# A change to a kernel

A Trainium2 kernel in raw Bass. Each change is traced through the code before it is run; then its result is given, and at the end why.

## The inputs

From the reference program:

~~~python
D_MODEL = 1024
BATCH = 1
SEQ = 1024
DEPTH = 1
SB_HEADS = 8
SB_HEAD_DIM = 64
SB_WIDTH = SB_HEADS * SB_HEAD_DIM
SB_BLOCK = 128
ML_HEADS = 4
ML_HEAD_DIM = 128
ML_WIDTH = ML_HEADS * ML_HEAD_DIM
ML_CHUNK = 64
CONV_WIDTH = 4
PEER_HEADS = 8
PEER_N_KEYS = 128
PEER_N_EXPERTS = PEER_N_KEYS * PEER_N_KEYS
PEER_QUERY_DIM = 256
PEER_HALF = PEER_QUERY_DIM // 2
PEER_TOPK = 16
PEER_TOKEN_BLOCK = 128
RMS_EPS = 1e-6
O_SB = 3 * SB_WIDTH
O_MLQK = O_SB + 2 * ML_WIDTH
O_MLV = O_MLQK + ML_WIDTH
O_MLO = O_MLV + ML_WIDTH
O_MLIF = O_MLO + 2 * ML_HEADS
IN_COLS = O_MLIF + 2 * D_MODEL
kernel_name = 'hybrid_sba_mlstm_peer'
_drawn_inputs = setup_inputs
def setup_inputs(seed: int = 0) -> dict:
    key = jax.random.key(seed)
    ks = jax.random.split(key, 18)
    f32 = jnp.float32
    nrm = lambda k, shape: jax.random.normal(k, shape, f32)
    return {
        'x': nrm(ks[0], (BATCH, SEQ, D_MODEL)),
        'norm_mix_w': 1.0 + 0.02 * nrm(ks[1], (DEPTH, D_MODEL)),
        'w_in': nrm(ks[2], (DEPTH, D_MODEL, IN_COLS)) * D_MODEL ** -0.5,
        'conv_w': nrm(ks[3], (DEPTH, CONV_WIDTH, 2 * ML_WIDTH)) * CONV_WIDTH ** -0.5,
        'conv_b': 0.02 * nrm(ks[4], (DEPTH, 2 * ML_WIDTH)),
        'b_igate': 0.1 * nrm(ks[5], (DEPTH, ML_HEADS)),
        'b_fgate': 3.0 + 3.0 * jax.random.uniform(ks[6], (DEPTH, ML_HEADS), f32),
        'mlstm_norm_w': 1.0 + 0.02 * nrm(ks[7], (DEPTH, ML_WIDTH)),
        'w_branch_sb': nrm(ks[8], (DEPTH, SB_WIDTH, D_MODEL)) * SB_WIDTH ** -0.5,
        'w_branch_ml': nrm(ks[9], (DEPTH, ML_WIDTH, D_MODEL)) * ML_WIDTH ** -0.5,
        'w_out': nrm(ks[10], (DEPTH, D_MODEL, D_MODEL)) * D_MODEL ** -0.5,
        'norm_ffn_w': 1.0 + 0.02 * nrm(ks[11], (DEPTH, D_MODEL)),
        'peer_w_query': nrm(ks[12], (DEPTH, D_MODEL, PEER_HEADS * PEER_QUERY_DIM)) * D_MODEL ** -0.5,
        'peer_keys1': nrm(ks[13], (DEPTH, PEER_HEADS, PEER_N_KEYS, PEER_HALF)) * PEER_HALF ** -0.5,
        'peer_keys2': nrm(ks[14], (DEPTH, PEER_HEADS, PEER_N_KEYS, PEER_HALF)) * PEER_HALF ** -0.5,
        'peer_u': nrm(ks[15], (DEPTH, PEER_N_EXPERTS, D_MODEL)) * D_MODEL ** -0.5,
        'peer_v': 0.5 * nrm(ks[16], (DEPTH, PEER_N_EXPERTS, D_MODEL)),
        'norm_final_w': 1.0 + 0.02 * nrm(ks[17], (D_MODEL,)),
    }
def setup_inputs(seed=0):
    import zlib
    import numpy as np
    out = dict(_drawn_inputs(seed))
    spreads = {}
    factors = {'conv_b': 3.329, 'b_igate': 8.0, 'mlstm_norm_w': 3.095, 'norm_final_w': 2.878}
    for name, (base, spread) in spreads.items():
        noise = np.random.default_rng([zlib.crc32(name.encode()), seed]).standard_normal(out[name].shape)
        drawn = base * np.exp(spread * noise) if base else spread * noise
        out[name] = __import__('jax').numpy.asarray(drawn.astype(out[name].dtype))
    for name, factor in factors.items():
        out[name] = (out[name] * factor).astype(out[name].dtype)
    return out
~~~

## The kernel

This version passes the check below. Parts that the changes do not touch are left out, as marked.

~~~python
import itertools
from contextlib import ExitStack
import numpy as np
import concourse.bass as bass
from concourse import mybir
F32 = mybir.dt.float32
I32 = mybir.dt.int32
U32 = mybir.dt.uint32
ALU = mybir.AluOpType
ACT = mybir.ActivationFunctionType
AX = mybir.AxisListType
P = 128
T = 1024
D = 1024
KD = D // P
TT = T // P
NCH = 512
# ... lines 18 to 22 left out
PH, NKEYS, TOPK = 8, 128, 16
NSEL = PH * TOPK
QT = 2 * PH
# ... lines 26 to 31 left out
NT = 2
N = NT * P
NB = TT // NT
# ... lines 35 to 49 left out
def build(nc, xT, x, vecs, w_feat, w_if, w_tok, w_merge, w_out, w_query, keysT, uv, rows, out):
    ctx = ExitStack()
    with ctx:
        def sem(name):
            return ctx.enter_context(nc.semaphore(name))
        def sb(name, shape, dt=F32):
            return ctx.enter_context(nc.sbuf_tensor(name, shape, dt))
# ... lines 57 to 61 left out
        ident = sb("ident", [P, P])
# ... lines 63 to 69 left out
        vals_sb = sb("vals_sb", [P, TT, SB_HEADS * SB_DIM])
        cmat = sb("cmat", [P, ML_HEADS, ML_DIM + 1])
        nvec = sb("nvec", [P, ML_HEADS, 36])
        tails = sb("tails", [P, N_CONV, CONV - 1])
        mcol = sb("mcol", [ML_HEADS, NB + 1])
# ... lines 75 to 80 stand in the diff
        A_MLK = A_MLQ + 4 * N
        A_MLV = A_MLK + 4 * N
        A_MG = A_MLV + 4 * N
        A_EXT = A_MG + KD * N
        A_REM = A_MLQ
# ... lines 86 to 100 left out
        mgT = cut(A_MG, KD * N).rearrange("p (k t) -> p k t", k=KD)
        hnT = mgT
# ... lines 103 to 125 left out
        HR = 3
        PP = NSEL // 2
        HP = P // 2
        rowsb = sb("rowsb", [P, RS, 2 * D])
        def early_out(n):
            return rowsb[:, 3 + n // 2, n % 2 * D:(n % 2 + 1) * D]
        def early_query(n):
            return rowsb[:, RS - 1, n * D:(n + 1) * D]
# ... lines 134 to 142 left out
        wide = sc[:, :, :].rearrange("p q k -> p (q k)")
        odd = sb("odd", [P, QT * NKEYS])[:, :]
# ... lines 145 to 156 left out
        hnrow = sb("hnrow", [P, HR, D])
        fnorm = sb("fnorm", [P, D])
        acc7 = sb("acc7", [P, D])
        zrow = hnrow[:, (TT + 1) % HR, :]
# ... lines 161 to 169 left out
        def hrow(b, t):
            if b == 0:
                return keys_sb[:, :, (NT + t) * N:(NT + t + 1) * N]
            if (b, t) in H_VALS:
                return vals_sb[:, TT - 2:TT, :].rearrange("p t (a c) -> p (t a) c", c=HQ)
            return ht[:, t, :].rearrange("p (a c) -> p a c", c=HQ)
        def quarters(ap):
            return ap.rearrange("p (a c) -> p a c", c=HQ)
        H_HERE = (0, NB - 1)
        H_VALS = ((1, 0),)
        H_AWAY = [i for i in range(TT) if i // NT not in H_HERE and (i // NT, i % NT) not in H_VALS]
        def sc_tile(i):
            flat = odd if i % NT == 1 else wide
            return (flat.rearrange("p (q k) -> p q k", k=NKEYS), flat.rearrange("p (h c) -> p h c", h=PH),
                    flat.rearrange("p (n a) -> p n a", a=TOPK))
        X = ps("mixp", [P, 4, NCH])
        yacc = ps("yacc", [P, 2, D])
        def B(n):
            return X[:, n, :] if n < 4 else yacc[:, n // 2 - 2, n % 2 * NCH:(n % 2 + 1) * NCH]
        consts_set, vec_loaded, wif_loaded = sem("consts_set"), sem("vec_loaded"), sem("wif_loaded")
        N_CONST = 17
        x_done = [sem(f"x_done{b}") for b in range(8)]
# ... lines 192 to 197 stand in the diff
        th_ready, rem_ready, wts_ready = sem("th_ready"), sem("rem_ready"), sem("wts_ready")
        neg_ready, ln_ready, m_ready, em_ready, exp_step = (sem(n) for n in (
            "neg_ready", "ln_ready", "m_ready", "em_ready", "exp_step"))
        conv_done, silu_th, qk_ready = sem("conv_done"), sem("silu_th"), sem("qk_ready")
        ex_ready, vw_ready, c_ready = sem("ex_ready"), sem("vw_ready"), sem("c_ready")
        q_ready, qs_ready, rinv_ready, yml_ready = sem("q_ready"), sem("qs_ready"), sem("rinv_ready"), sem("yml_ready")
        kept, mgs_ready, mg_ready = sem("kept"), sem("mgs_ready"), sem("mg_ready")
        xrow_loaded, nrow_loaded = [sem(f"xrow_loaded{t}") for t in range(NT)], sem("nrow_loaded")
        ssq_ready, std_ready, hn_ready = sem("ssq_ready"), sem("std_ready"), sem("hn_ready")
        h_stored = [sem(f"h_stored{i}") for i in range(TT)]
        kT_loaded = [sem(f"kT_loaded{u}") for u in range(2)]
        mix_step, act_step = sem("mix_step"), sem("act_step")
        io_set, first_ready = sem("io_set"), sem("first_ready")
        k_step, experts_ready, gexp_done, gate_step = (sem(n) for n in ("k_step", "experts_ready", "gexp_done", "gate_step"))
        row_loaded = [sem(f"row_loaded{s}") for s in range(RS)]
        h7_loaded, f7_loaded = sem("h7_loaded"), sem("f7_loaded")
        dot_done, gelu_done, wg_done, diag_done, v_done = (sem(n) for n in (
            "dot_done", "gelu_done", "wg_done", "diag_done", "v_done"))
        z7_ready, half_ready = sem("z7_ready"), sem("half_ready")
        y7_part, far_ready, sum7_ready = sem("y7_part"), sem("far_ready"), sem("sum7_ready")
        y7_ready, ss7_ready, std7_ready, rs7_ready, o7_ready, o7_stored = (sem(n) for n in (
# ... lines 219 to 239 left out
        taken, done = [0] * 8, [0] * 8
        def put(key, bank, signals=1):
            place[key] = (bank, taken[bank], done[bank], signals)
            taken[bank] += 1
            done[bank] += signals
        for b in range(NB):
# ... lines 246 to 260 left out
            put(("if", b, 0), 0)
            put(("acol", b), 0)
            for n in range(N_CONV):
                put(("mlqk", b, n), 1 + n % 3)
            put(("mlv", b, 0), 0, 0)
            put(("mlv", b, 1), 3, 4)
            for h in range(ML_HEADS):
                put(("mw", b, h), 1)
                put(("s", b, h), 0)
                put(("nd", b, h), 1, 2)
                if b < NB - 1:
                    put(("kc", b, h), 0, 2)
            for k, (name, n) in enumerate(BULK):
                put((name, b, n), 3 if name == "bsb" else 4 if b == 0 and k % 2 == 1 else 2)
            put(("rb", b, 0), 0)
            put(("rb", b, 1), 1)
# ... lines 277 to 283 stand in the diff
            for g in range(4):
                if (b, g) == (0, 0):
                    put(("q0", 0), 4, 2)
                    put(("sc0", 0), 5)
                    put(("q0", 1), 6, 2)
                    put(("qry", 0, 0, 1), 1, 2)
                else:
                    for f in range(2):
                        put(("qry", b, g, f), 2 * (g % 2) + f, 4 * f)
                for t in range(NT):
                    put(("sc", b, g, t), 2 * (g % 2) + t)
        def bank(key):
            return place[key][0]
        def ready(eng, key, part=None):
            q = place[key]
            eng.wait_ge(x_done[q[0]], q[2] + (q[3] if part is None else part))
        def emptied(eng, key):
            eng.wait_ge(x_taken[place[key][0]], place[key][1] + 1)
        def vacant(eng, key):
            if place[key][1] > 0:
                eng.wait_ge(x_taken[place[key][0]], place[key][1])
# ... lines 305 to 319 left out
        N_MIX, N_OUT, N_HN, N_QRY = len(BULK) + 5, KD + 1, 3, len(QRY) + 3
# ... lines 321 to 359 left out
        N_FIRST = N_NORM + N_PROJ1 + N_PROJ2 + N_MIX + 1
        TOP_EACH, BLOCK_END = 9, 44
# ... lines 362 to 408 left out
        N_HEAD = N_FIRST + 4
        N_REST = N_QRY - 5
        for s in range(N_REST):
            steps[s][0] = 1
        for b in range(1, NB):
            lo = N_REST - 3 if b == 1 else NT * (b - 1) * PP - PP + BLOCK_END
# ... lines 415 to 426 left out
        with nc.Block() as block:
            @block.sync
            def _(sp):
# ... lines 430 to 432 left out
                def load_unit(g):
# ... lines 434 to 461 left out
                    else:
                        k0, g0 = 2 * (k % 4), k // 4
                        ins = sp.dma_start(two, w_query[:, k0:k0 + 2, g0 * NCH:(g0 + 1) * NCH])
                    ins.then_inc(w_loaded[u], 16)
                def refill(b, unit):
                    g = RING_AT[b, unit] + WR
                    if g < len(RING):
                        key, part = unit_key(b, unit)
                        ready(sp, key, part)
                        load_unit(g)
                def mix(b):
                    if b == 0:
                        for t in range(NT):
                            sp.dma_start(xr[:, t, :], x[t * P:(t + 1) * P, :]).then_inc(x_loaded[t], 16)
                        sp.dma_start(vec[:, :], vecs).then_inc(vec_loaded, 16)
                        sp.dma_start(xn, xT.rearrange("(k p) t -> p k t", p=P)[:, :, 0:N]).then_inc(xT_loaded, 16)
                        for n in range(WR):
                            load_unit(n)
# ... lines 480 to 485 stand in the diff
                    for k in range(N_PROJ1):
                        if k < len(PROJ1):
                            refill(b, PROJ1[k])
                        yield
# ... lines 490 to 495 left out
                    for k in range(N_MIX):
# ... lines 497 to 500 left out
                        if b == 0 and 4 <= k < 4 + KD:
                            sp.dma_start(early_out(k - 4), w_out[:, k - 4, :]).then_inc(outw_loaded, 16)
                        if b == 0 and 4 + KD <= k < 6 + KD:
                            n = k - 4 - KD
                            sp.dma_start(early_query(n).rearrange("p (n c) -> p n c", n=4), head_query(n)).then_inc(firstq_loaded, 16)
# ... lines 506 to 519 left out
                later = [mix(b) for b in range(NB)]
# ... lines 521 to 526 left out
                sp.wait_ge(o7_ready, TT)
                sp.dma_start(out[(TT - 1) * P:TT * P, 0:NCH], zrow[:, 0:NCH]).then_inc(o7_stored, 16)
                sp.wait_ge(half_ready, 1)
                sp.dma_start(out[(TT - 1) * P:TT * P, NCH:D], zrow[:, NCH:D]).then_inc(o7_stored, 16)
                sp.wait_ge(o7_stored, (TT + 1) * 16)
            @block.tensor
            def _(pe):
# ... lines 534 to 538 left out
                def full(b, unit, at, src):
                    w = weights(b, unit)
                    key, part = unit_key(b, unit)
# ... lines 542 to 548 left out
                    last.then_inc(x_done[bank(key)], 1)
                def by_token(b, unit):
                    name, n = unit
                    w = weights(b, unit)
                    for t in range(NT):
                        key = (name, b, t)
                        if n == 0:
                            vacant(pe, key)
                        for c in range(2):
                            last = pe.matmul(B(bank(key)), xn[:, 2 * n + c, t * P:(t + 1) * P],
                                             w[:, c * NCH:(c + 1) * NCH], start=n == 0 and c == 0, stop=n == 3 and c == 1)
                    last.then_inc(x_done[bank(key)], 1)
                def query(b, unit):
                    g, m = divmod(unit[1], 4)
                    w = weights(b, unit)
                    for f in range(4):
                        key = ("qry", b, g, f // 2)
                        at = f % 2 * N
                        if m == 0 and f % 2 == 0:
                            vacant(pe, key)
                        for c in range(2):
                            last = pe.matmul(B(bank(key))[:, at:at + N], w[:, c * NCH + f * P:c * NCH + (f + 1) * P],
# ... lines 571 to 587 stand in the diff
                        key = ("hT", b, t, c)
                        vacant(pe, key)
                        for j in range(4):
# ... lines 591 to 610 stand in the diff
                    key = ("qry", 0, 0, 1)
                    if m == 0:
                        vacant(pe, key)
                    for f in range(2):
                        for c in range(4):
                            last = pe.matmul(B(bank(key))[:, f * N:(f + 1) * N], w[:, (2 * c + f) * P:(2 * c + f + 1) * P],
                                             hnT[:, 4 * m + c, :], start=m == 0 and c == 0 and f == 0,
                                             stop=m == 1 and c == 3 and f == 1)
                    last.then_inc(x_done[bank(key)], 1)
                def output(b, unit):
# ... lines 621 to 629 left out
                    last.then_inc(x_done[bank(key)], 1)
                def branch(b, unit, src):
                    w = weights(b, unit)
                    key, part = unit_key(b, unit)
# ... lines 634 to 639 left out
                    last.then_inc(x_done[bank(key)], 1)
                def mix(b):
                    t0 = NT * b
                    for k in range(N_NORM):
# ... lines 644 to 650 left out
                        elif k == 1:
                            for c in range(4):
# ... lines 653 to 658 left out
                                last.then_inc(x_done[c], 1)
# ... lines 660 to 670 left out
                    def logits(v, g):
                        hp, il = queries[v]
                        n = min(NCH, (t0 + il + 1) * P - g * NCH)
                        for h in range(2):
# ... lines 675 to 677 left out
                            pe.matmul(B(at)[:, 0:n], sbq[own, hp, il * P:(il + 1) * P],
                                      keys_sb[own, hp, g * NCH:g * NCH + n], start=True, stop=True).then_inc(x_done[at], 1)
# ... lines 680 to 746 left out
                    for k in range(N_MIX):
# ... lines 748 to 753 left out
                        if h < ML_HEADS and s == 0:
# ... lines 755 to 758 left out
                            last.then_inc(x_done[1], 1)
                            vacant(pe, ("s", b, h))
                            pe.matmul(X[:, 0, 0:N], mlk[:, h, 0:P], mlq[:, h, :], start=True, stop=True)
                            pe.matmul(X[:, 0, N:N + P], mlk[:, h, P:N], mlq[:, h, P:N], start=True,
                                      stop=True).then_inc(x_done[0], 1)
                        if h < ML_HEADS and s == 2:
# ... lines 765 to 772 left out
                            pe.matmul(X[:, 1, P:N], vtok(h, 1), ex[:, N:N + P], start=False, stop=True).then_inc(x_done[1], 1)
                            if b < NB - 1:
# ... lines 775 to 777 left out
                                last.then_inc(x_done[0], 1)
# ... lines 779 to 784 left out
                        if h < ML_HEADS and s == 3:
# ... lines 786 to 789 left out
                            pe.matmul(X[0:36, 1, 0:N], pick[:, 4 - h:40 - h], sqb, start=True, stop=True).then_inc(x_done[1], 1)
                            if b < NB - 1:
# ... lines 792 to 794 left out
                                last.then_inc(x_done[0], 1)
                        if k == AT_ROWS + 2:
                            pe.wait_ge(rinv_ready, b + 1)
                            for r in range(2):
                                vacant(pe, ("rb", b, r))
                                for f in range(2):
                                    last = pe.matmul(X[:, r, f * N:(f + 1) * N], sel[:, 2 * r + f, :], arow, start=True, stop=True)
                                last.then_inc(x_done[r], 1)
                        if AT_BML <= k < AT_BML + 4:
                            if k == AT_BML:
                                pe.wait_ge(yml_ready, (b + 1) * ML_HEADS)
                            branch(b, BRML[k - AT_BML], mlq)
                        yield
# ... lines 808 to 819 stand in the diff
                        at = bank(("sc0", 0))
                        for f in range(2):
                            last = pe.matmul(B(at)[:, f * P:(f + 1) * P], qT[:, f, 0:P], kTc[:, 0, f * P:(f + 1) * P],
# ... lines 823 to 832 stand in the diff
                            pe.wait_ge(mg_ready, KD * b + k + 1)
                            output(b, OUTP[k])
                        yield
                    for k in range(N_HN if b > 0 else 0):
                        if k == 1:
                            for t in range(NT):
                                turn_rows(b, t)
                        yield
                    for k in range(2 if b == 0 else 0, N_QRY):
                        if k == 0:
                            for t in range(NT):
                                for c in range(2):
                                    emptied(pe, ("hT", b, t, c))
# ... lines 846 to 850 left out
                        if k >= 4 and k % 4 == 0:
# ... lines 852 to 859 left out
                            for t in range(NT):
# ... lines 861 to 865 left out
                                last.then_inc(x_done[bank(key)], 1)
                        yield
                def add_rows(i, p):
                    if (i, p) == (0, 0):
                        for n in range(4, 8):
                            pe.wait_ge(x_taken[n], taken[n])
# ... lines 872 to 895 left out
                later = [mix(b) for b in range(NB)]
# ... lines 897 to 965 left out
            def _(act):
                marks = [0]
                def mark(ins):
                    ins.then_inc(act_step, 1)
                    marks[0] += 1
                def settle():
                    act.wait_ge(act_step, marks[0])
                def keep(key, to, src, fn=ACT.Copy, **kw):
                    ready(act, key)
                    act.activation(to, src, fn, **kw).then_inc(x_taken[bank(key)], 1)
# ... lines 976 to 988 left out
                def mix(b):
                    t0 = NT * b
                    for k in range(N_NORM):
# ... lines 992 to 998 left out
                        if k == 2:
# ... lines 1000 to 1004 left out
                            for c in range(KD if b > 0 else 0):
                                key = ("xt", b, c // 2)
                                ready(act, key)
                                ins = act.activation(xn[:, c, :], B(bank(key))[:, c % 2 * N:(c % 2 + 1) * N], ACT.Copy,
                                                     scale=vec[:, V_NORM1 + c:V_NORM1 + c + 1])
# ... lines 1010 to 1052 left out
                    def proj2(k):
# ... lines 1054 to 1064 left out
                        if 2 <= k < 2 + N_CONV:
# ... lines 1066 to 1074 left out
                            ins = act.activation((mlq if n < 4 else mlk)[:, n % 4, :], B(bank(key))[:, 0:N], ACT.Identity,
                                                 scale=vec[:, at:at + 1], bias=vec[:, at + 1:at + 2])
# ... lines 1077 to 1080 left out
                            ins.then_inc(x_taken[bank(key)], 1)
                        if 4 <= k < 4 + N_CONV:
# ... lines 1083 to 1087 left out
                            act.activation(th[:, n % 2, :], src[:, n % 4, :], ACT.Tanh, scale=0.5).then_inc(silu_th, 1)
# ... lines 1089 to 1108 left out
                    for k in range(N_MIX):
# ... lines 1110 to 1125 left out
                        if h < ML_HEADS and s == 1:
                            emptied(act, ("mw", b, h))
                            act.activation(ex[:, 0:NEX], ex[:, 0:NEX], ACT.Exp, scale=-1.0).then_inc(ex_ready, 1)
                        if h < ML_HEADS and s == 3:
                            ready(act, ("nd", b, h), 1)
                            act.activation(sqb, X[:, 1, 0:N], ACT.Square)
                            act.activation(mlq[:, h, :], X[:, 1, 0:N], ACT.Copy).then_inc(kept, 1)
                            if b < NB - 1:
                                ready(act, ("kc", b, h), 1)
                                act.activation(ktok[:, 0:N], X[:, 0, 0:N], ACT.Copy).then_inc(kept, 1)
                        if k == len(BULK):
                            if b < 2:
                                for t in range(NT):
                                    act.dma_start(hrow(b, t), quarters(x[(t0 + t) * P:(t0 + t + 1) * P, :])).then_inc(xrow_loaded[t], 16)
# ... lines 1140 to 1142 left out
                        if k == AT_ROWS:
                            act.wait_ge(q_ready, b + 1)
                            act.activation(arow, arow, ACT.Sqrt, scale=4.0).then_inc(qs_ready, 1)
                        yield
                    def square_row(t):
                        emptied(act, ("o", b, 2 * t + 1))
                        act.activation(quarters(hnrow[:, (t0 + t) % HR, :]), hrow(b, t), ACT.Square,
                                       accum_out=ssq[:, t:t + 1]).then_inc(ssq_ready, 1)
# ... lines 1151 to 1156 stand in the diff
                        act.activation(ss7[:, 1:2], eps[:, 0:1], ACT.Sqrt)
# ... lines 1158 to 1177 stand in the diff
                            act.wait_ge(yml_ready, ML_HEADS * (b + 1))
                            act.dma_start(nrow, rows[0:1, :].broadcast_to([P, D])).then_inc(nrow_loaded, 16)
                        if k == 2:
                            act.wait_ge(mg_ready, KD * (b + 1))
                            for g in range(2):
                                load_keys(g)
                        yield
                    for k in range(N_HN if b > 0 else 0):
                        for t in range(NT):
                            if k == 0:
                                emptied(act, ("o", b, 2 * t + 1))
                                if t0 + t in H_AWAY:
                                    act.dma_start(h_dram[(t0 + t) * P:(t0 + t + 1) * P, :], ht[:, t, :]
                                                  ).then_inc(h_stored[t0 + t], 16)
                                act.wait_ge(dot_done, (t0 - 1) * NSEL)
# ... lines 1193 to 1196 left out
                        if k == 0:
                            act.wait_ge(ssq_ready, t0 + NT)
# ... lines 1199 to 1201 left out
                    for k in range(2 if b == 0 else 0, N_QRY):
# ... lines 1203 to 1209 left out
                        if k >= 4 and k % 4 == 0:
                            g = k // 4 - 1
                            ready(act, ("qry", b, g, 1))
                            for f in range(1 if (b, g) == (0, 0) else 0, 2):
                                key = ("qry", b, g, f)
                                keep(key, qT[:, 2 * f:2 * f + 2, :], B(bank(key)).rearrange("p (c t) -> p c t", c=2))
                        if k >= 5 and k % 4 == 1:
                            g = k // 4 - 1
                            for t in range(NT):
                                key = ("sc", b, g, t)
                                if t == 0:
                                    if b > 0:
# ... lines 1222 to 1230 stand in the diff
                    if (i, first) == (0, 0):
                        act.wait_ge(first_ready, 1)
                    else:
                        act.wait_ge(experts_ready, 4 * i + (first + count) // 2)
                    act.activation(gate[:, i % 2, own], gate_raw[:, own], ACT.Exp).then_inc(gexp_done, 1)
# ... lines 1236 to 1239 left out
                def spread(i, p):
# ... lines 1241 to 1249 left out
                    for k in (2 * p, 2 * p + 1):
                        s = k % RS
                        act.activation(wg[:, s:s + 1], gmt[:, s:s + 1], ACT.Copy,
                                       scale=gate[:, i % 2, k:k + 1]).then_inc(wg_done, 1)
# ... lines 1254 to 1258 left out
                def last_weights():
                    for j in range(2):
# ... lines 1261 to 1265 left out
                        act.activation(wg[:, s:s + 1], gmt[:, s:s + 1], ACT.Copy,
                                       scale=gate[:, (TT - 1) % 2, k:k + 1]).then_inc(wg_done, 1)
                        act.wait_ge(wg_done, (TT - 1) * NSEL + k + 1)
                        act.activation(diag[:, s, :], ident7[:, :], ACT.Copy, scale=wg[:, s:s + 1]).then_inc(diag_done, 1)
# ... lines 1270 to 1277 left out
                def norm(i):
                    act.wait_ge(y7_ready, 2 * (i + 1))
                    act.activation(wide[:, 0:D], acc7[:, :], ACT.Square, accum_out=ss7[:, 0:1]).then_inc(ss7_ready, 1)
                    act.wait_ge(ss7_ready, i + 1)
                    act.activation(ss7[:, 1:2], ss7[:, 0:1], ACT.Sqrt, scale=1.0 / D, bias=eps[:, 0:1]).then_inc(std7_ready, 1)
                act.wait_ge(consts_set, 1)
                act.activation(ss7[:, 1:2], eps[:, 0:1], ACT.Sqrt)
                later = [mix(b) for b in range(NB)]
# ... lines 1286 to 1329 left out
            def _(dve):
                marks = [0]
                def mark(ins):
                    ins.then_inc(mix_step, 1)
                    marks[0] += 1
                def settle():
                    dve.wait_ge(mix_step, marks[0])
                def mix(b):
                    t0 = NT * b
# ... lines 1339 to 1385 left out
                    def conv(n):
# ... lines 1387 to 1389 left out
                        for lag in range(CONV - 1, 0, -1):
                            at = V_CONV + n * (CONV + 1) + CONV - 1 - lag
                            lo = lag if b == 0 else 0
                            ins = dve.scalar_tensor_tensor(dst[:, lo:N], pre[:, n % 2, 4 - lag + lo:4 - lag + N], vec[:, at:at + 1],
# ... lines 1394 to 1450 left out
                    def merge_sb(n):
# ... lines 1452 to 1455 left out
                        ins = dve.scalar_tensor_tensor(mgT[:, n, :], sgt[:, n % 2, :], 1.0, X[:, 3, at:at + N], ALU.add, ALU.mult)
# ... lines 1457 to 1460 left out
                    for k in range(N_MIX):
# ... lines 1462 to 1476 left out
                        if h < ML_HEADS and s == 2:
# ... lines 1478 to 1485 left out
                            dve.scalar_tensor_tensor(ex[:, 0:NEX], X[:, 0, 0:NEX], QK_SCALE, ex[:, 0:NEX], ALU.mult,
                                                     ALU.mult).then_inc(x_taken[0], 1)
                        if 1 <= h <= ML_HEADS and s == 0:
# ... lines 1489 to 1492 left out
                            for r0, at in ((0, N), (32, 0)):
# ... lines 1494 to 1496 left out
                                else:
                                    ins = dve.tensor_tensor(own, own, X[r0:r0 + ML_HEADS, 1, at:at + N], ALU.add)
                            ins.then_inc(x_taken[1], 1)
                            if b < NB - 1:
# ... lines 1501 to 1503 left out
                                else:
                                    ins = dve.scalar_tensor_tensor(cmat[:, e, :], cmat[:, e, :], dcol[:, e:e + 1],
                                                                   X[:, 0, N:N + ML_DIM + 1], ALU.mult, ALU.add)
                                ins.then_inc(x_taken[0], 1)
# ... lines 1508 to 1522 left out
                        if k == AT_ROWS + 1:
                            dve.wait_ge(qs_ready, b + 1)
                            dve.reciprocal(arow, arow).then_inc(rinv_ready, 1)
                        if k == AT_ROWS + 3:
                            for r in range(2):
                                ready(dve, ("rb", b, r))
                                for f in range(2):
                                    e = 2 * r + f
                                    ins = dve.scalar_tensor_tensor(mlq[:, e, :], mlq[:, e, :], vec[:, V_MLNORM + e:V_MLNORM + e + 1],
                                                                   X[:, r, f * N:(f + 1) * N], ALU.mult, ALU.mult)
                                ins.then_inc(x_taken[r], 1)
                            for e in range(ML_HEADS):
                                emptied(dve, ("rb", b, e // 2))
                                emptied(dve, ("mlo", b, e))
                                dve.scalar_tensor_tensor(mlq[:, e, :], mlo[:, e, :], 1.0, mlq[:, e, :], ALU.add,
                                                         ALU.mult).then_inc(yml_ready, 1)
                        if k > AT_BML:
# ... lines 1540 to 1542 left out
                            for n in (2 * j, 2 * j + 1):
                                emptied(dve, ("gml", b, n))
                                at = n % 2 * N
                                ins = dve.scalar_tensor_tensor(gml(n), gml(n), 1.0, B(bank(key))[:, at:at + N],
                                                               ALU.add, ALU.mult)
                            ins.then_inc(x_taken[bank(key)], 1)
                            emptied(dve, key)
                            for n in (2 * j, 2 * j + 1):
                                if n % 2 == 0:
                                    dve.wait_ge(mgs_ready, 4 * b + j + 1)
                                else:
                                    emptied(dve, ("bsb", b, j))
                                dve.tensor_tensor(mgT[:, n, :], mgT[:, n, :], gml(n), ALU.add).then_inc(mg_ready, 1)
                        yield
                    def add_input(n):
# ... lines 1558 to 1583 stand in the diff
                            dve.wait_ge(xrow_loaded[0], 16 * (b + 1))
                            if b < 2:
                                dve.wait_ge(xrow_loaded[1], 16 * (b + 1))
                            ready(dve, ("o", b, 3))
                            for n in range(4):
                                add_input(n)
                        yield
                    for k in range(N_HN if b > 0 else 0):
                        if k == 1:
                            dve.wait_ge(std_ready, b + 2)
                            mark(dve.reciprocal(ssq[:, 0:NT], ssq[:, NT:2 * NT]))
                            dve.wait_ge(nrow_loaded, 16 * (b + 1))
                            settle()
# ... lines 1597 to 1609 left out
                def top_parts(i, first, count):
# ... lines 1611 to 1689 left out
                    dve.tensor_tensor(gate_raw[:, own].rearrange("p (h k) -> p h k", h=count), top[:, two, :],
                                      top[:, two, 0:1].broadcast_to([P, count, TOPK]), ALU.subtract).then_inc(
                                          first_ready if (i, first, count) == (0, 0, 1) else experts_ready, 1)
                    yield
                def gates(i, first, count):
# ... lines 1695 to 1700 left out
                    dve.reciprocal(gs[:, heads], gs[:, heads]).then_inc(gate_step, 1)
                    dve.wait_ge(gate_step, n * 3 + 2)
                    dve.tensor_tensor(g3, g3, gs[:, heads].unsqueeze(2).broadcast_to([P, count, TOPK]),
                                      ALU.mult).then_inc(gate_step, 1)
                def dot(i, k):
# ... lines 1706 to 1712 left out
                    dve.tensor_tensor_reduce(rowsb[:, s, 0:D], rowsb[:, s, 0:D], hnrow[:, i % HR, :], 1.0, 0.0,
                                             ALU.mult, ALU.add, dots[:, s:s + 1]).then_inc(dot_done, 1)
                def residual(i):
# ... lines 1716 to 1720 left out
                    for c in range(D // NCH):
                        at = slice(c * NCH, (c + 1) * NCH)
                        h_ = quarters(acc7[:, at]) if i in H_AWAY else hrow(i // NT, i % NT)[:, 2 * c:2 * c + 2, :]
                        dve.tensor_tensor(quarters(acc7[:, at]), h_, quarters(yacc[:, 0, at]), ALU.add).then_inc(y7_part, 1)
                def residual_far(i):
                    for c in range(D // NCH):
# ... lines 1727 to 1729 left out
                        dve.tensor_tensor(acc7[:, at], acc7[:, at], hnrow[:, i % HR, at], ALU.add).then_inc(y7_ready, 1)
                def final_norm(i):
                    dve.wait_ge(std7_ready, i + 1)
                    dve.reciprocal(ss7[:, 0:1], ss7[:, 1:2]).then_inc(rs7_ready, 1)
                    dve.wait_ge(rs7_ready, i + 1)
                    dve.wait_ge(f7_loaded, 16)
                    dve.scalar_tensor_tensor(acc7[:, :], acc7[:, :], ss7[:, 0:1], fnorm[:, :], ALU.mult, ALU.mult).then_inc(o7_ready, 1)
                dve.wait_ge(vec_loaded, 16)
# ... lines 1738 to 1747 stand in the diff
                parts = itertools.chain.from_iterable(top_parts(*each) for each in todo)
                for i in range(TT):
                    for p in range(PP):
                        dot(i, 2 * p)
# ... lines 1752 to 1756 left out
                        for _n in range(parts_at[i][p]):
                            next(parts, None)
# ... lines 1759 to 1781 left out
                dve.tensor_tensor(acc7[:, 0:NCH], acc7[:, 0:NCH], hnrow[:, i % HR, 0:NCH], ALU.add).then_inc(y7_ready, 1)
                dve.wait_ge(y7_ready, 2 * TT)
                dve.wait_ge(f7_loaded, 16)
                for n, c in enumerate((1, 0)):
                    at = slice(c * NCH, (c + 1) * NCH)
                    dve.tensor_tensor(zrow[:, at], acc7[:, at], fnorm[:, at], ALU.mult).then_inc(z7_ready, 1)
                dve.wait_ge(std7_ready, TT)
                dve.reciprocal(sum7[:, 0:1], ss7[:, 1:2]).then_inc(rs7_ready, 1)
                dve.wait_ge(rs7_ready, TT)
                dve.wait_ge(z7_ready, 2)
                dve.tensor_scalar(zrow[:, 0:NCH], zrow[:, 0:NCH], sum7[:, 0:1], None, ALU.mult).then_inc(o7_ready, 1)
def kernel(**inputs):
# ... lines 1794 to 1817 left out
    rows = np.stack([a["norm_ffn_w"][0], a["norm_final_w"]])
# ... lines 1819 to 1836 left out
~~~

## The check

Each version is built for the chip and then run in the instruction-level simulator with its race detector on. The run must end, and the outputs must be finite and agree with the reference within bounds. A version can fail by a data race, a semaphore race, a deadlock, NaN or inf, wrong values, a read of memory that it has not written, or a refusal by the build. The simulator fills memory that was never written with NaN and refuses most reads of bytes that still belong to an earlier tile.

## Change 1, to the kernel above

~~~diff
--- before.py
+++ after.py
@@ -75,6 +75,8 @@
         dcol = sb("dcol", [P, ML_HEADS])
         acol = sb("acol", [P, ML_HEADS, NT])
         ssq = sb("ssq", [P, 2 * NT])
+        root0 = sb("root0", [P, NT])
+        wcol = sb("wcol", [P, KD])
         wt = sb("wt", [P, WR, KD * P])
         A_SBQ = KD * N
         A_MLQ = A_SBQ + 4 * N
@@ -192,6 +194,7 @@
         x_taken = [sem(f"x_taken{b}") for b in range(8)]
         xT_loaded, ones_set, roots_spread, xn_part = (sem(n) for n in ("xT_loaded", "ones_set", "roots_spread", "xn_part"))
         outw_loaded, firstq_loaded = sem("outw_loaded"), sem("firstq_loaded")
+        wcol_loaded, root_ready, half_turned = sem("wcol_loaded"), sem("root_ready"), sem("half_turned")
         w_loaded = [sem(f"w_loaded{u}") for u in range(WR)]
         x_loaded = [sem(f"x_loaded{t}") for t in range(NT)]
         xsq_ready, xstd_ready, scale_ready = sem("xsq_ready"), sem("xstd_ready"), sem("scale_ready")
@@ -277,7 +280,7 @@
             for n in range(4):
                 put(("bml", b, n), n % 2)
             for n in range(4):
-                put(("o", b, n), n, n % 2 if b == 0 else KD if n == 3 else 0)
+                put(("o", b, n), n, 1 if b == 0 else KD if n == 3 else 0)
             for t in range(NT):
                 for c in range(2):
                     put(("hT", b, t, c), 2 * t + c)
@@ -480,6 +483,8 @@
                         sp.wait_ge(consts_set, N_CONST)
                         sp.dma_start(wif[:, :, 0:ML_HEADS], w_if[:, :, 0:ML_HEADS]).then_inc(wif_loaded, 16)
                         sp.dma_start(wif[:, :, 32:32 + ML_HEADS], w_if[:, :, ML_HEADS:2 * ML_HEADS]).then_inc(wif_loaded, 16)
+                        sp.dma_start(wcol[:, :], rows[0, :].rearrange("(k p) -> p k", p=P),
+                                     allow_slow_non_contiguous=True).then_inc(wcol_loaded, 16)
                         sp.dma_start(fnorm[:, :], rows[1:2, :].broadcast_to([P, D])).then_inc(f7_loaded, 16)
                     for k in range(N_NORM):
                         yield
@@ -571,17 +576,24 @@
                                              hnT[:, 2 * m + c, :], start=m == 0 and c == 0 and f % 2 == 0,
                                              stop=m == 3 and c == 1 and f % 2 == 1)
                     last.then_inc(x_done[bank(key)], 1)
-                def first_out(t, n):
-                    if (t, n) == (0, 0):
+                def first_out(t, c, n):
+                    if (t, c, n) == (0, 0, 0):
                         pe.wait_ge(outw_loaded, 16 * KD)
-                    for c in range(2):
-                        key = ("o", 0, 2 * t + c)
-                        if n == 0:
-                            vacant(pe, key)
-                        last = pe.matmul(B(bank(key)), mgT[:, n, t * P:(t + 1) * P], early_out(n)[:, c * NCH:(c + 1) * NCH],
-                                         start=n == 0, stop=n == KD - 1)
+                    key = ("o", 0, 2 * t + c)
+                    if n == 0:
+                        vacant(pe, key)
+                    last = pe.matmul(B(bank(key)), mgT[:, n, t * P:(t + 1) * P], early_out(n)[:, c * NCH:(c + 1) * NCH],
+                                     start=n == 0, stop=n == KD - 1)
                     if n == KD - 1:
                         last.then_inc(x_done[bank(key)], 1)
+                def turn_sum(t, c):
+                    key = ("hT", 0, t, c)
+                    emptied(pe, ("o", 0, 2 * t + c))
+                    vacant(pe, key)
+                    for j in range(4):
+                        at = j % 2 * P
+                        last = pe.transpose(B(bank(key))[:, j * P:(j + 1) * P], hrow(0, t)[:, 2 * c + j // 2, at:at + P], ident[:, :])
+                    last.then_inc(x_done[bank(key)], 1)
                 def turn_rows(b, t):
                     pe.wait_ge(hn_ready, NT * b + t + 1)
                     for c in range(2):
@@ -591,20 +603,21 @@
                             at = (4 * c + j) * P
                             last = pe.transpose(B(bank(key))[:, j * P:(j + 1) * P], hnrow[:, (NT * b + t) % HR, at:at + P], ident[:, :])
                         last.then_inc(x_done[bank(key)], 1)
-                def first_query(t):
+                def first_query(t, m):
                     key = ("q0", t)
-                    for c in range(2):
-                        emptied(pe, ("hT", 0, t, c))
-                    vacant(pe, key)
-                    pe.wait_ge(firstq_loaded, 32)
-                    for m in range(2):
-                        w = early_query(m)
-                        for f in range(2):
-                            for c in range(4):
-                                last = pe.matmul(B(bank(key))[:, f * P:(f + 1) * P], w[:, (2 * c + f) * P:(2 * c + f + 1) * P],
-                                                 hnT[:, 4 * m + c, t * P:(t + 1) * P], start=m == 0 and c == 0 and f == 0,
-                                                 stop=m == 1 and c == 3 and f == 1)
-                        last.then_inc(x_done[bank(key)], 1)
+                    emptied(pe, ("hT", 0, t, m))
+                    if m == 0:
+                        vacant(pe, key)
+                        pe.wait_ge(firstq_loaded, 32)
+                    else:
+                        pe.wait_ge(half_turned, t + 1)
+                    w = early_query(m)
+                    for f in range(2):
+                        for c in range(4):
+                            last = pe.matmul(B(bank(key))[:, f * P:(f + 1) * P], w[:, (2 * c + f) * P:(2 * c + f + 1) * P],
+                                             hnT[:, 4 * m + c, t * P:(t + 1) * P], start=m == 0 and c == 0 and f == 0,
+                                             stop=m == 1 and c == 3 and f == 1)
+                    last.then_inc(x_done[bank(key)], 1)
                 def query_head(unit):
                     m = unit[1] - 2
                     w = weights(0, unit)
@@ -808,12 +821,16 @@
                     if b == 0:
                         for n in range(KD):
                             pe.wait_ge(mg_ready, n + 1)
-                            first_out(0, n)
-                        for n in range(3):
-                            first_out(1, n)
-                        turn_rows(0, 0)
-                        first_out(1, 3)
-                        first_query(0)
+                            first_out(0, 0, n)
+                        for n in range(5):
+                            first_out(0, 1, n)
+                        turn_sum(0, 0)
+                        for n in range(5, KD):
+                            first_out(0, 1, n)
+                        first_query(0, 0)
+                        turn_sum(0, 1)
+                        first_query(0, 1)
+                        first_out(1, 0, 0)
                         emptied(pe, ("q0", 0))
                         vacant(pe, ("sc0", 0))
                         pe.wait_ge(kT_loaded[0], 16)
@@ -823,10 +840,14 @@
                                              start=True, stop=True)
                         last.then_inc(x_done[at], 1)
                         yield
-                        for n in range(4, KD):
-                            first_out(1, n)
-                        turn_rows(0, 1)
-                        first_query(1)
+                        for n in range(1, KD):
+                            first_out(1, 0, n)
+                        for n in range(KD):
+                            first_out(1, 1, n)
+                        turn_sum(1, 0)
+                        turn_sum(1, 1)
+                        for m in range(2):
+                            first_query(1, m)
                         yield
                     for k in range(N_OUT if b > 0 else 0):
                         if k < KD:
@@ -1151,6 +1172,14 @@
                     def keep_turned(t, c):
                         key = ("hT", b, t, c)
                         keep(key, hnT[:, 4 * c:4 * c + 4, t * P:(t + 1) * P], B(bank(key)).rearrange("p (k t) -> p k t", k=4))
+                    def keep_weighted(t, c, chunks, done):
+                        key = ("hT", 0, t, c)
+                        ready(act, key)
+                        for j in chunks:
+                            k = 4 * c + j
+                            last = act.activation(hnT[:, k, t * P:(t + 1) * P], B(bank(key))[:, j * P:(j + 1) * P], ACT.Copy,
+                                                  scale=wcol[:, k:k + 1])
+                        last.then_inc(done, 1)
                     if b == 0:
                         act.wait_ge(yml_ready, ML_HEADS)
                         act.dma_start(nrow, rows[0:1, :].broadcast_to([P, D])).then_inc(nrow_loaded, 16)
@@ -1158,20 +1187,21 @@
                         act.wait_ge(mg_ready, KD)
                         for g in range(2):
                             load_keys(g)
+                        act.wait_ge(wcol_loaded, 16)
                         for t in range(NT):
+                            if t == 1:
+                                yield
+                            keep_weighted(t, 0, range(4), x_taken[bank(("hT", 0, t, 0))])
                             square_row(t)
+                            keep_weighted(t, 1, range(2), half_turned)
                             act.wait_ge(ssq_ready, t + 1)
                             act.activation(ssq[:, NT + t:NT + t + 1], ssq[:, t:t + 1], ACT.Sqrt, scale=1.0 / D,
                                            bias=eps[:, 0:1]).then_inc(std_ready, 1)
-                            if t == 1:
-                                yield
-                            keep_turned(t, 0)
-                            if t == 1:
-                                keep_turned(t, 1)
                             keep(("q0", t), qT[:, 0:2, t * P:(t + 1) * P],
                                  B(bank(("q0", t)))[:, 0:2 * P].rearrange("p (c t) -> p c t", c=2))
                             if t == 0:
-                                keep(("sc0", 0), wide[:, 0:2 * P], B(bank(("sc0", 0)))[:, 0:2 * P])
+                                act.wait_ge(root_ready, 1)
+                                keep(("sc0", 0), wide[:, 0:2 * P], B(bank(("sc0", 0)))[:, 0:2 * P], scale=root0[:, 0:1])
                             yield
                     for k in range(N_OUT if b > 0 else 0):
                         if k == 0:
@@ -1222,9 +1252,13 @@
                                         act.wait_ge(experts_ready, 4 * (t0 - 1) + 4)
                                         act.wait_ge(ss7_ready, t0 - 1)
                                     lo = 2 * P if (b, g) == (0, 0) else 0
-                                    keep(key, wide[:, g * NCH + lo:(g + 1) * NCH], B(bank(key))[:, lo:NCH])
+                                    keep(key, wide[:, g * NCH + lo:(g + 1) * NCH], B(bank(key))[:, lo:NCH],
+                                         scale=root0[:, 0:1] if b == 0 else 1.0)
                                 else:
-                                    keep(key, odd[:, g * NCH:(g + 1) * NCH], B(bank(key)))
+                                    if (b, g) == (0, 0):
+                                        act.wait_ge(root_ready, NT)
+                                    keep(key, odd[:, g * NCH:(g + 1) * NCH], B(bank(key)),
+                                         scale=root0[:, 1:2] if b == 0 else 1.0)
                         yield
                 def gates(i, first, count):
                     own = slice(TOPK * first, TOPK * (first + count))
@@ -1558,26 +1592,29 @@
                         own = hrow(b, n // 2)[:, n % 2 * 2:n % 2 * 2 + 2, :]
                         dve.scalar_tensor_tensor(own, quarters(X[:, n, :]), 0.5, own, ALU.mult, ALU.add).then_inc(x_taken[n], 1)
                     def normed(t):
-                        dve.scalar_tensor_tensor(quarters(hnrow[:, (t0 + t) % HR, :]), hrow(b, t), ssq[:, t:t + 1],
+                        root = root0 if b == 0 else ssq
+                        dve.scalar_tensor_tensor(quarters(hnrow[:, (t0 + t) % HR, :]), hrow(b, t), root[:, t:t + 1],
                                                  quarters(nrow), ALU.mult, ALU.mult).then_inc(hn_ready, 1)
                     if b == 0:
                         for t in range(NT):
                             dve.wait_ge(xrow_loaded[t], 16)
-                            ready(dve, ("o", b, 2 * t + 1))
                             for n in (2 * t, 2 * t + 1):
+                                ready(dve, ("o", b, n))
                                 add_input(n)
                             if t == 1:
                                 yield
+                            key = ("hT", b, t, 1)
+                            dve.wait_ge(wcol_loaded, 16)
+                            ready(dve, key)
+                            dve.tensor_tensor(hnT[:, 6:8, t * P:(t + 1) * P],
+                                              B(bank(key))[:, 2 * P:4 * P].rearrange("p (k t) -> p k t", k=2),
+                                              wcol[:, 6:8].unsqueeze(2).broadcast_to([P, 2, P]), ALU.mult
+                                              ).then_inc(x_taken[bank(key)], 1)
                             dve.wait_ge(std_ready, t + 1)
-                            mark(dve.reciprocal(ssq[:, t:t + 1], ssq[:, NT + t:NT + t + 1]))
+                            dve.reciprocal(root0[:, t:t + 1], ssq[:, NT + t:NT + t + 1]).then_inc(root_ready, 1)
                             dve.wait_ge(nrow_loaded, 16)
-                            settle()
+                            dve.wait_ge(root_ready, t + 1)
                             normed(t)
-                            if t == 0:
-                                key = ("hT", b, t, 1)
-                                ready(dve, key)
-                                dve.tensor_copy(hnT[:, 4:8, t * P:(t + 1) * P], B(bank(key)).rearrange("p (k t) -> p k t", k=4)
-                                                ).then_inc(x_taken[bank(key)], 1)
                             yield
                     for k in range(N_OUT if b > 0 else 0):
                         if k == KD:
@@ -1738,10 +1775,9 @@
                 later = [mix(b) for b in range(NB)]
                 for _n in range(N_FIRST):
                     next(later[0])
-                for n, _part in enumerate(top_parts(0, 0, 1)):
-                    if n == 5:
-                        next(later[0])
-                for _n in range(N_HEAD - N_FIRST):
+                for _part in top_parts(0, 0, 1):
+                    pass
+                for _n in range(1 + N_HEAD - N_FIRST):
                     next(later[0])
                 gates(0, 0, 1)
                 todo = [(0, 1, 1)] + [(0, 2 * g, 2) for g in range(1, 4)] + [(i, 2 * g, 2) for i in range(1, TT) for g in range(4)]
~~~

### Trace

1. Hunks in order.
   - New SBUF `root0 [P,2]` and `wcol [P,8]`.
   - New semaphores `wcol_loaded, root_ready, half_turned`.
   - `("o",0,n)` now signals 1 for each n.
   - SP loads `wcol` from `rows[0]`.
   - PE: `first_out` is split per half `c`, `turn_sum` transposes the un-normalised sum, and `first_query` is split per `m`. The block 0 order is rewritten.
   - ACT: `keep_weighted` writes `hnT` times `wcol`; block 0 is reordered; `sc0` and `sc` evacuations scale by `root0`.
   - DVE: `normed` uses `root0` in block 0, and DVE takes chunks 6 and 7 of `hnT`.
   - DVE driver: `top_parts(0,0,1)` runs whole, then `1 + N_HEAD - N_FIRST` steps.

2. Space and operands. Growth is 8 + 32 bytes a partition, small against the unseen total, and three semaphores. The `wcol` DMA has a 4-byte-run DRAM source, 1024 elements over 128 partitions: slow, far below any descriptor limit. Its keyword cannot be checked from the printed lines. `wcol[p,k] = rows[0, 128k+p]`, which matches chunk k of `hnT`. ACT waits `wcol_loaded` 16 and so does DVE, so no read precedes the load.

3. Is the arithmetic the same? Scores are linear in the query, so the per-token factor 1/rms can move to the score. Tokens lie on partitions in `sc`, so `scale=root0[:, t:t+1]` is a per-partition scalar. `sc0` and `wide` use column 0, `odd` uses column 1, and every g of block 0 carries the scale. For g = 0, `lo = 2 * P` keeps the `sc0` part of `wide` from being overwritten. The dots still use `hnrow`, normalised in `normed` with `root0` and `nrow`. Values agree up to rounding.

4. Does `turn_sum` address the right chunk? For c=1, j=3: quarter 2+1=3, at=128, so feature 3*256+128 = 896 = 7*128. For c=0, j=0: feature 0. `keep_weighted` uses k=4c+j for the same column block j. DVE's `B(...)[:, 2*P:4*P]` for c=1 is j=2,3, chunks 6,7, against `wcol[:, 6:8]`. All eight chunks are written for each t.

5. Counters. `first_out(t,c,7)` increments `x_done[2t+c]` once, for all four n, matching the new 1. `turn_sum` gives one per hT key. `first_query(t,m)` gives 1 for each m, two for `("q0",t)`. `x_taken`: bank 0 gets `add_input(0)`, then ACT's last of four activations; bank 1 gets `add_input(1)`, then DVE's `tensor_tensor`; banks 2 and 3 likewise. ACT's half of c=1 goes to `half_turned`, one per t. `std_ready` still totals 2 in block 0, so block 1's `b + 2` = 3 holds. `mark` and `settle` leave together, and `root_ready` replaces them with wait t+1.

6. `hnT` is `mgT`: does an evacuation overwrite an input still needed? After `turn_sum(0,0)` ACT may write chunks 0..3, columns 0:128. PE then runs `first_out(0,1,5..7)`, which reads chunks 5..7 of those columns; chunks 0..4 were read by earlier matmuls, and the Trainium skill states that matmuls complete in program order. Chunks 4..7 are written only after `turn_sum(0,1)`, behind chunk 7's read. For t=1 both transposes follow all sixteen `first_out(1,..)`; while t=0 is evacuated, those read columns 128:256, disjoint. No overwrite.

7. Transpose input: `hrow(0,t)` is written by `add_input(2t+c)` in quarters 2c and 2c+1, and `emptied(pe, ("o", 0, 2*t+c))` waits exactly that. Its later overwriting, by keys of blocks 2 and 3, comes long after through PE's own later outputs.

8. Bank 1 after `hT(0,0,1)`: `vacant` for `("qry",0,0,1)` counts only DVE's take. Could PE write while ACT still reads chunks 4,5? `first_query(0,1)` has already waited `half_turned` ≥ 1, and PE issues in order. Bank 3 is covered by `half_turned` ≥ 2 in `first_query(1,1)`. Those waits, together with `emptied` in `first_query` for DVE's chunks 6 and 7, also cover all the `hnT` writes that `query_head` reads.

9. Do ACT and DVE meet in that bank? After `ready(act, key)` ACT reads columns 0:256 of bank 1; after the same count DVE reads 256:512. Nothing orders the two. They write different chunks and read different columns, so no bytes race. The Trainium skill says that even ScalarE and VectorE reads of one bank and quadrant at once raise a collision on silicon. On the chip this is a real hazard. The check is the simulator with a race detector; whether it counts two reads is not shown, and two reads are not a data race in the ordinary sense. This remains open as the main risk.

10. Deadlock, t=0. PE: `o0`, five of `o1`, then waits DVE add 0, which needs only `o0` and `xrow_loaded`. `turn_sum(0,0)`, the rest of `o1`. ACT takes hT c=0, then `square_row` waits add 1, which DVE does after `o1`. `first_query(0,0)` waits ACT's first take, which precedes the square. `turn_sum(0,1)` follows; ACT's half, `std_ready`, and DVE's half (which waits only hT and `wcol`) follow. `first_query(0,1)` waits both halves. ACT keeps `q0`, PE makes `sc0` after `first_out(1,0,0)`, whose bank 2 was freed in the mix stage. `root_ready` 1 needs only `std_ready` 1. No cycle.

11. Generator steps. DVE yields in block 0: end of t=0, middle of t=1, end of t=1; three as before. Formerly 1 + 4 `next` calls followed the first N_FIRST; now 5 in one go. `top_parts(0,0,1)` needs `sc0`, which ACT keeps in its t=0 part. ACT still has three yields: end of t=0, start of t=1, end of t=1. If ACT's `gates` stands before t=1, it needs `first_ready`, which DVE gives without any t=1 work. If it stands after, ACT waits for `turn_sum(1,0)`, which needs DVE's add 2, reached once `top_parts` ends. Either position (the driver lines are left out) completes. PE keeps two yields in block 0.

12. `root0` lifetime and `ssq`. DVE's reciprocal reads `ssq[:, 2+t]` after `std_ready` t+1. ACT rewrites `ssq` in block 1 after its `root_ready` ≥ NT wait at `("sc",0,0,1)`. `root0` is written only in block 0. `normed` overwrites `hnrow`'s Square dump after `std_ready`, itself behind `ssq_ready`. These are ordered.

13. Engine rules for the new instructions. The DVE `tensor_tensor` has one PSUM input and one SBUF broadcast, with fp32 SBUF output. The ACT Copy with a pointer scale has a form already used with `vec`. `first_query`'s start flag stays on the first matmul only, in bank 4 or 6; the transposes interleaved with it go to bank 1, so the open group's bits are untouched.

14. Weighing: bytes, counts, steps and values all close. The riskiest new access is the shared evacuation of `("hT",0,t,1)`. Its reuse is closed by `pe.wait_ge(half_turned, t + 1)`, while the read-with-read meeting stays a smaller possibility of a bank conflict being reported; the unseen keyword and driver lines add a little. A pass is the likelier outcome.

Verdict before the run: it passes the check (chance of passing: 75 in 100).

### Result

The version failed with a data race.

~~~text
PsumBankConflict: PSUM bank conflict (core 0): Activation READ(mixp) and the earlier DVE READ(mixp) both use PSUM bank 1, partitions 0-31, and nothing orders them: the earlier instruction is DVE instruction #177 and engine Activation is only synchronized with DVE instructions through #176.
Prior Instruction I-20544 : DVE TensorTensor wait:S[x_done1]>=24 out=[dt.float32@area_set+7680:[[11272, 128], [256, 2], [1, 128]]] in=[dt.float32@mixp_set+768:[[2048, 128], [1, 256]], dt.float32@wcol_set+6:[[8, 128], [1, 2], [0, 128]]] op=AluOpType.mult  update:S[x_taken1]++1
Current Instruction I-14398 : ACT Activation wait:S[x_done1]>=24 out=[dt.float32@area_set+7168:[[11272, 128], [1, 128]]] in=[dt.float32@mixp_set+512:[[2048, 128], [1, 128]], 0, dt.float32@wcol_set+4:[[8, 128], [1, 1]], 0] func=ActivationFunctionType.Copy 
~~~

## Trying a fix

Step 9 found this fault. The DVE TensorTensor, `mixp_set+768` with `wcol_set+6`, is DVE's half of `("hT", 0, 0, 1)`; the Activation, `mixp_set+512` with `wcol_set+4`, opens ACT's half. Both wait only for `x_done1` at 24, in bank 1; `t == 1` repeats it in bank 3.

~~~diff
--- before.py
+++ after.py
@@ -1606,4 +1606,5 @@
                             key = ("hT", b, t, 1)
                             dve.wait_ge(wcol_loaded, 16)
+                            dve.wait_ge(half_turned, t + 1)
                             ready(dve, key)
                             dve.tensor_tensor(hnT[:, 6:8, t * P:(t + 1) * P],
~~~

DVE now reads the bank only after `half_turned` reaches `t + 1`, which ACT signals with its second read there, so banks 1 and 3 are both covered. No count or space changes. ACT reaches that signal needing only DVE's adds, which come earlier, and DVE already waited for `std_ready`, given later by ACT, so no new cycle arises. The remaining risk is a second fault behind this one, likely in left-out lines around `dot` or the drivers. Chance of passing: 84 in 100.

The patched version passed the check.

The pass confirms the order for both `t`; no run tested bank 3 alone, and the patched version was not run on a chip. This cures the fault and gives up the overlap of the two evacuations; `pe.wait_ge(half_turned, t + 1)` is now implied by `emptied`. The forecast's "needing only DVE's adds" is false for `t == 1`: before its second part ACT also passes `act.wait_ge(root_ready, 1)`, which DVE signals.

## Why change 1 failed

The rule is kept by bank and quadrant, not by bytes, and reads against reads count: the message applies it and the Trainium skill's PSUM page states it. Before the change each bank of `hT` had a single evacuating engine in block 0. A chip could be harmed: overlapping ScalarE and VectorE reads, disjoint columns included, raised `PSUM_COLLISION` and mostly returned wrong data.

The trace in hindsight. Step 9 had the fault and left it open as the main risk, but set against it that "two reads are not a data race in the ordinary sense". The ordinary sense was the wrong measure: the run counted this bank conflict as a data race. Step 14 then called the unordered pair "a smaller possibility", though no wait in the printed code orders it on any schedule.

Step 8 is right that `half_turned` protects PE's reuse of the bank. In the failing version that wait orders PE after ACT and leaves ACT against DVE open; the patched version makes DVE wait on the same semaphore. Step 10 holds, and the added wait closes no cycle because before its half ACT waits only for DVE work that comes earlier, not for DVE's half of the same `t`.

To carry over. When a change lets two different engines access one PSUM bank and quadrant, as by splitting its evacuation between ScalarE and VectorE, look for a chain of waits that orders those two accesses, directly or through a third engine. Disjoint columns and read-only access do not excuse its absence within a bank and quadrant.
